# A change to a kernel

A Trainium2 kernel in Tile. Each change is traced through the code before it is run; then its result is given, and at the end why.

## The inputs

From the reference program:

~~~python
D_MODEL = 1024
BATCH = 1
SEQ = 512
DEPTH = 1
HEAD_DIM = 64
ROPE_DIM = HEAD_DIM // 4
ROPE_THETA = 500000.0
NORM_EPS = 1e-6
ATTN_SCALE = HEAD_DIM ** -0.5
NSA_HEADS = 8
NSA_GROUPS = 2
NSA_REP = NSA_HEADS // NSA_GROUPS
CMP_LEN = 32
CMP_STRIDE = 16
CMP_HIDDEN = 256
SEL_BLOCK = 64
SEL_TOPN = 8
WINDOW = 512
WIN_QBLOCK = 128
NSA_QCHUNK = 64
MOBA_HEADS = 8
MOBA_BLOCK = 256
MOBA_TOPK = 3
MOBA_QCHUNK = 16
PAD_MULT = 256
D_FF = ((-(-8 * D_MODEL // 3)) + 255) // 256 * 256
PLE_DIM = 256
IN_SPLITS = ((NSA_HEADS * HEAD_DIM,) + (NSA_GROUPS * HEAD_DIM,) * 6 + (3 * NSA_HEADS,)
             + (MOBA_HEADS * HEAD_DIM,) * 3 + (D_MODEL, D_MODEL))
IN_COLS = sum(IN_SPLITS)
IN_CUTS = tuple(int(c) for c in np.cumsum(IN_SPLITS)[:-1])
kernel_name = 'hybrid_nsa_moba_swiglu_ple'
_drawn_inputs = setup_inputs
def setup_inputs(seed: int = 0) -> dict:
    key = jax.random.key(seed)
    ks = jax.random.split(key, 25)
    def normal(k, shape, scale):
        return jax.random.normal(k, shape, jnp.float32) * scale
    def gain(k, n):
        return 1.0 + 0.1 * jax.random.normal(k, (DEPTH, n), jnp.float32)
    L, dh = DEPTH, HEAD_DIM
    nsa_w, moba_w = NSA_HEADS * dh, MOBA_HEADS * dh
    return {
        'x': normal(ks[0], (BATCH, SEQ, D_MODEL), 1.0),
        'p': normal(ks[1], (DEPTH, BATCH, SEQ, PLE_DIM), 1.0),
        'positions': jnp.tile(jnp.arange(SEQ, dtype=jnp.int32)[None, :], (BATCH, 1)),
        'g_mix': gain(ks[2], D_MODEL),
        'w_in': normal(ks[3], (L, D_MODEL, IN_COLS), D_MODEL ** -0.5),
        'nsa_q_gain': gain(ks[4], dh),
        'nsa_kc_gain': gain(ks[5], dh),
        'nsa_ks_gain': gain(ks[6], dh),
        'nsa_kw_gain': gain(ks[7], dh),
        'nsa_pe_k': normal(ks[8], (L, CMP_LEN, dh), 0.1),
        'nsa_pe_v': normal(ks[9], (L, CMP_LEN, dh), 0.1),
        'nsa_ck_w1': normal(ks[10], (L, CMP_LEN * dh, CMP_HIDDEN), (CMP_LEN * dh) ** -0.5),
        'nsa_ck_w2': normal(ks[11], (L, CMP_HIDDEN, dh), CMP_HIDDEN ** -0.5),
        'nsa_cv_w1': normal(ks[12], (L, CMP_LEN * dh, CMP_HIDDEN), (CMP_LEN * dh) ** -0.5),
        'nsa_cv_w2': normal(ks[13], (L, CMP_HIDDEN, dh), CMP_HIDDEN ** -0.5),
        'moba_q_gain': gain(ks[14], dh),
        'moba_k_gain': gain(ks[15], dh),
        'w_up_nsa': normal(ks[16], (L, nsa_w, D_MODEL), nsa_w ** -0.5),
        'w_up_moba': normal(ks[17], (L, moba_w, D_MODEL), moba_w ** -0.5),
        'w_out': normal(ks[18], (L, D_MODEL, D_MODEL), D_MODEL ** -0.5),
        'g_ffn': gain(ks[19], D_MODEL),
        'w_ffn_in': normal(ks[20], (L, D_MODEL, 2 * D_FF), D_MODEL ** -0.5),
        'w_ffn_out': normal(ks[21], (L, D_FF, D_MODEL), D_FF ** -0.5),
        'g_ple': gain(ks[22], D_MODEL),
        'w_ple_gate': normal(ks[23], (L, D_MODEL, D_MODEL), D_MODEL ** -0.5),
        'w_ple_proj': normal(ks[24], (L, PLE_DIM, D_MODEL), PLE_DIM ** -0.5),
    }
def setup_inputs(seed=0):
    import zlib
    import numpy as np
    out = dict(_drawn_inputs(seed))
    spreads = {}
    factors = {'nsa_q_gain': 7.878,
     'nsa_kc_gain': 8.0,
     'nsa_ks_gain': 8.0,
     'nsa_kw_gain': 8.0,
     'nsa_pe_k': 8.0,
     'nsa_pe_v': 4.021,
     'moba_q_gain': 7.311,
     'moba_k_gain': 7.804,
     'g_ple': 3.466}
    for name, (base, spread) in spreads.items():
        noise = np.random.default_rng([zlib.crc32(name.encode()), seed]).standard_normal(out[name].shape)
        drawn = base * np.exp(spread * noise) if base else spread * noise
        out[name] = __import__('jax').numpy.asarray(drawn.astype(out[name].dtype))
    for name, factor in factors.items():
        out[name] = (out[name] * factor).astype(out[name].dtype)
    return out
~~~

## The kernel

This version passes the check below. Parts that the changes do not touch are left out, as marked.

~~~python
from contextlib import ExitStack, nullcontext
import numpy as np
import concourse.bass as bass
import concourse.tile as tile
from concourse import mybir
from concourse._compat import with_exitstack
from concourse.masks import make_identity
F32 = mybir.dt.float32
F32R = mybir.dt.float32r
I32 = mybir.dt.int32
AF = mybir.ActivationFunctionType
OP = mybir.AluOpType
AX = mybir.AxisListType
PSUM = bass.MemoryType.PSUM
S = 512
D = 1024
KT = D // 128
QT = S // 128
DH = 64
# ... lines 20 to 26 stand in the diff
CH = 256
BIG = 1.0e30
WARM = 10
BIG_BUFS = 33
FILL_RATE = (0.95, 0.65, 80)
BEFORE_UM = 3
SCALE = "vvva"
INV_FREQ = [float.fromhex(v) for v in (
    "0x1.0000000000000p+0", "0x1.8d275e0000000p-3", "0x1.3411900000000p-5", "0x1.ddee9c0000000p-8",
    "0x1.72ba440000000p-10", "0x1.1f91f00000000p-12", "0x1.be21880000000p-15", "0x1.5a0f4e0000000p-17")]
def split_two_pi():
    from fractions import Fraction
    rest = Fraction(6283185307179586476925286766559, 10 ** 30)
    parts = []
    for _ in range(6):
        e = 0
        while rest * 2 ** e < 32:
            e += 1
        q = int(rest * 2 ** e)
        parts.append(float(Fraction(q, 2 ** e)))
        rest -= Fraction(q, 2 ** e)
    return parts
# ... lines 49 to 76 stand in the diff
            self.nc.vector.tensor_sub(l[:, a:b], t[:, a:b], h[:, a:b].bitcast(F32))
            yield
    def split(self, upto):
        while self.n_split < min(upto, len(self.units)):
            run(self.parts())
    def ahead(self):
        self.split(self.n_get + 2)
    def get(self, key):
        i = self.n_get
        assert self.units[i][0] == key, (self.units[i][0], key)
        self.n_get += 1
        self.split(i + self.depth)
        self.load(i + 6)
        return self.done.pop(i)
def run(gen):
    for _ in gen:
        pass
def weave(main, side, ratio=1.0, later=None, turn=0):
    acc, alive = 0.0, True
    for n, _ in enumerate(main):
        acc += ratio if later is None or n < turn else later
        while acc >= 1.0 and alive:
            acc -= 1.0
            try:
                next(side)
            except StopIteration:
                alive = False
        yield
    if alive:
        yield from side
def delay(gen, n):
    for _ in range(n):
        yield
    yield from gen
def chain(*gens):
    for g in gens:
        yield from g
def ordered(pattern, **gens):
    for c in pattern:
        if c != ".":
            next(gens[c], None)
        yield
    for g in gens.values():
        run(g)
def steps(gen, n):
    for _ in range(n):
        next(gen, None)
class Slabs:
    def __init__(self, make, name, dt=F32R):
        self.make, self.name, self.dt, self.tiles = make, name, dt, {}
    def tile(self, i):
        if i not in self.tiles:
            self.tiles[i] = self.make(f"{self.name}{i}", self.dt)
        return self.tiles[i]
    def __getitem__(self, k):
        return self.tile(k // 2)[:, k % 2, :]
@with_exitstack
def hybrid_kernel(ctx: ExitStack, tc: tile.TileContext, a, out):
    nc = tc.nc
    cp = ctx.enter_context(tc.tile_pool(name="cp", bufs=1))
    big = ctx.enter_context(tc.tile_pool(name="big", bufs=BIG_BUFS))
    wp = ctx.enter_context(tc.tile_pool(name="wp", bufs=3))
    pp = ctx.enter_context(tc.tile_pool(name="pp", bufs=3))
    sp = ctx.enter_context(tc.tile_pool(name="sp", bufs=5))
    ps = ctx.enter_context(tc.tile_pool(name="ps", bufs=1, space=PSUM))
# ... lines 142 to 147 stand in the diff
        return t.rearrange("p a b -> p (a b)")
    def slabs(name, dt=F32R):
        return Slabs(t4, name, dt)
    def t2(name, dt=F32):
        return sp.tile([128, 512], dt, name=name, tag="t2")
    def t5(name, dt=F32):
        return pp.tile([128, 1280], dt, name=name, tag="t5")
    def bank(name, tag, dt=F32):
        return ps.tile([128, 512], dt, name=name, tag=tag, bufs=2)
    def four(name, tags):
        return [bank(f"{name}{t}", tags[t // 2]) for t in range(QT)]
    def small(name, shape, dt=F32, bufs=2):
        return sp.tile(shape, dt, name=name, tag=name.rstrip("0123456789_"), bufs=bufs)
    def mixed(*names):
        for i in range(4):
            for nm in names:
                yield (nm, i), a[nm][i], {"cb": 512, "cc": 560}.get(nm, 1024)
    units = [*mixed("qm")]
    units += [(("kvc", i), a["kvc"][i], 1024) for i in range(2)]
    units += [*mixed("km", "k1"), *mixed("cb"), *mixed("v1", "qn"), *mixed("cc"), *mixed("vm")]
# ... lines 168 to 183 stand in the diff
    gv = cp.tile([128, 3, KT], F32, name="gv")
    A.dma_start(gv, a["gv"])
    pos_i = cp.tile([128, 5], I32, name="pos_i")
    A.dma_start(pos_i, a["pos"])
    xin = slabs("xin", F32)
    xh, xl = slabs("xh"), slabs("xl")
    def norm_split(src, gain, h, l):
        return (A.activation(h, src, AF.Copy, scale=gain).ins,
                V.scalar_tensor_tensor(l, src, gain, h.bitcast(F32), op0=OP.mult, op1=OP.subtract).ins)
    ssum = cp.tile([128, 512], F32, name="ssum")
    def add_square(src, first):
        if first:
            A.activation(ssum, src, AF.Square)
        else:
            q = t2("sqx")
            A.activation(q, src, AF.Square)
            G.tensor_tensor(ssum, ssum, q, op=OP.add)
    ones = cp.tile([128, 128], F32, name="ones")
    V.memset(ones, 1.0)
    wb = bank("warm", "v")
    for _ in range(WARM):
        T.matmul(wb[:, 0:128], ones, ones, start=True, stop=True)
    for kt in range(KT):
        nc.sync.dma_start(xin[kt], a["xT"][kt])
        if kt in (0, 3, 5):
            W.load(W.n_raw + 1)
    first = W.parts()
    next(first)
    for kt in range(KT):
        in_order = norm_split(xin[kt], gv[:, 0, kt:kt + 1], xh[kt], xl[kt])
        if kt == 0:
            with tc.issue_after(in_order[0]):
                next(first)
    xn = [t4(f"xn{tt}", F32) for tt in range(QT)]
    sq = cp.tile([128, QT], F32, name="sq")
    for tt in range(QT):
        nc.sync.dma_start(flat(xn[tt]), a["xN"][tt])
        A.activation(flat(xn[tt]), flat(xn[tt]), AF.Square, accum_out=sq[:, tt:tt + 1])
    hg = cp.tile([128, 6, 16], F32, name="hg")
    nc.sync.dma_start(hg, a["hg"].rearrange("(o h) d -> o h d", o=1).broadcast_to([128, 6, 16]))
    kg = cp.tile([128, 6], F32, name="kg")
    nc.sync.dma_start(kg[0:64], a["hgT"])
    pe = cp.tile([128, 2, 16], F32, name="pe")
    nc.sync.dma_start(pe, a["pe"])
    ident = cp.tile([128, 128], F32, name="ident")
    make_identity(nc, ident)
    identr = cp.tile([128, 128], F32R, name="identr")
    V.tensor_copy(identr, ident)
    pos_sum = cp.tile([64, 64], F32, name="pos_sum")
    V.tensor_copy(pos_sum, ident[0:64, 0:64])
    G.affine_select(pos_sum, pos_sum, pattern=[[0, 64]], base=-31, channel_multiplier=1,
                    compare_op=OP.not_equal, fill=1.0)
    half_neg = cp.tile([128, 32], F32, name="half_neg")
# ... lines 237 to 246 left out
        G.affine_select(t, t, pattern=[[128, t.shape[1]], [-16, NCMP]], base=-31, channel_multiplier=1,
                        compare_op=OP.is_ge, fill=f)
    cs2 = cp.tile([128, 5, 16], F32, name="cs2")
    sn2 = cp.tile([128, 5, 16], F32, name="sn2")
    def rope_tables():
# ... lines 252 to 267 left out
        ab = small("rb_", [128, 5, 8], bufs=1)
# ... lines 269 to 274 left out
    def rms_stats(name, tags="ss", sums=None):
        if sums is None:
            sums = bank(name + "b", tags[0])[:, :QT]
            for i in range(QT):
                T.matmul(sums[:, i:i + 1], ssum[:, i * 128:(i + 1) * 128], ones[:, 0:1], start=True, stop=True)
        ms = small("ms_", [128, QT])
        V.tensor_scalar(ms, sums, 1.0 / D, EPS, op0=OP.mult, op1=OP.add)
        rn = cp.tile([128, QT], F32, name=name + "rn")
        G.tensor_tensor(rn, ms, half_neg[:, :QT], op=OP.pow)
        rhn = cp.tile([128, QT], F32, name=name + "rh")
        V.tensor_scalar(rhn, rn, 0.5, None, op0=OP.mult)
        c = bank(name + "c", tags[1])
        dg = t2("dg")
        for i in range(QT):
            V.tensor_scalar(dg[:, i * 128:(i + 1) * 128], ident, rhn[:, i:i + 1], None, op0=OP.mult)
            T.matmul(c[:, i * 128:(i + 1) * 128], ones, dg[:, i * 128:(i + 1) * 128], start=True, stop=True)
        rb = cp.tile([128, 512], F32, name="rb", tag="rb", bufs=1)
        V.tensor_copy(rb, c)
        return rb, rn, rhn
    def natural(nm, n, banks):
        for u in range(4):
            wh, wl = W.get((nm, u))
            for tt in range(QT):
                sl = slice(tt * 128, (tt + 1) * 128)
                for j in range(2):
                    kt = 2 * u + j
                    h, l = xh[kt], xl[kt]
                    mh, ml = wh[:, j * n:(j + 1) * n], wl[:, j * n:(j + 1) * n]
# ... lines 303 to 308 left out
    def tmm(o, wh, wl, j, h, l, start, stop):
        sl = slice(j * 128, (j + 1) * 128)
        with tc.issue_after(anchors[-1]) if anchors else nullcontext():
            T.matmul(o, wh[:, sl], h, start=start, stop=False)
            T.matmul(o, wh[:, sl], l, start=False, stop=False)
            T.matmul(o, wl[:, sl], h, start=False, stop=stop)
    def ttile(key, o):
        wh, wl = W.get(key)
        for kt in range(KT):
            tmm(o, wh, wl, kt, xh[kt], xl[kt], kt == 0, kt == KT - 1)
            yield
    def head_norm(srcs, nh, np_, groups, rn=None, tt0=0, tables=None):
# ... lines 321 to 325 left out
        for g in groups:
# ... lines 327 to 330 left out
            ss, f = (small(nm, [128, 16])[p, :w] for nm in ("ss_", "hf_"))
# ... lines 332 to 362 left out
    tts = lambda tt: slice(tt * 128, (tt + 1) * 128)
    def split_turned(src, hl, gain):
        g = None if gain is None else gain[src[1]]
        x, hi, lo = src[0], hl[src[1]], hl[slice(64, 128) if src[1].start == 0 else slice(0, 64)]
# ... lines 367 to 402 left out
    nat = natural("qm", 512, qm_b)
# ... lines 404 to 410 left out
    G.affine_select(kgs, kgs, pattern=[[0, 6]], base=-16, channel_multiplier=1, compare_op=OP.is_ge, fill=1.0)
# ... lines 412 to 414 left out
    V.tensor_tensor(r20, rn0, rn0, op=OP.mult)
# ... lines 416 to 426 left out
    QM, KM, QN = slabs("QM"), slabs("KM"), slabs("QN")
# ... lines 428 to 448 left out
        V.scalar_tensor_tensor(kt_, o, 2.0, rb0, op0=OP.mult, op1=OP.mult)
# ... lines 450 to 472 left out
    def kv_chunk(banks, i, gi, tag):
        W.ahead()
        for tt in range(QT):
# ... lines 476 to 483 left out
        e, raw = (t2(nm).rearrange("p (k n) -> p k n", k=QT) for nm in ("kve", "kvr"))
        for tt in range(QT):
# ... lines 486 to 495 left out
    def hidden(nm, tag):
        o = bank(nm + "hid", tag)
        for u in range(4):
            wh, wl = W.get((nm + "1", u))
# ... lines 500 to 521 left out
    def cmp_kv(i, nm, tag):
# ... lines 523 to 526 left out
        th = t2("cth")[:, :128]
# ... lines 528 to 530 left out
        bv = th.rearrange("p (m c) -> p m c", m=2)
# ... lines 532 to 565 left out
    def cmp_scores():
        cd = t4("CD", F32)
        for half in range(2):
# ... lines 569 to 589 left out
            sv = s.rearrange("p (q h) -> p q h", q=2)
# ... lines 591 to 603 left out
    def beside(nat, ahead, after, side, wait):
        side = delay(side, wait)
# ... lines 606 to 621 left out
    side = ordered("fk.h.kh.c.hckh.c.c", f=finish(rest[1:]), h=heads(km_t, KM, "a", kg[:, 5:6]), c=cmp_kv(0, "k", "a"), k=kn)
# ... lines 623 to 626 left out
    side = ordered("ff", f=finish(rest))
# ... lines 628 to 631 left out
    side = ordered("khkhchch.c......kss.ss.ss.s.s", c=cmp_kv(1, "v", "a"), h=qn_h, k=kn, s=cmp_scores())
# ... lines 633 to 642 left out
    marks = []
    mark = cp.tile([128, 24], F32, name="mark")
    P_OFF = [0, 128, 384, 768]
    def attention(jobs):
# ... lines 647 to 649 left out
        def score(job, st, qts):
            b = bank("sb", "s")
            off = 0
            for qt in qts:
# ... lines 654 to 660 left out
                V.tensor_tensor_reduce(out=p, in0=o, in1=big_mask[:, 512 - n:512], op0=OP.add, op1=OP.min,
                                       scale=1.0, scalar=3.0e38, accum_out=st["m"][:, qt:qt + 1])
# ... lines 663 to 677 left out
        def turn(job, st, kbs):
            b = bank("pt", "b")
            off = 0
            for kb in kbs:
                st["off", kb] = off
                for qt in range(kb, QT):
                    last = T.transpose(b[:, off:off + 128],
# ... lines 685 to 696 left out
        def apply(job, st, kb):
# ... lines 698 to 700 left out
            cols = slice(st["off", kb], st["off", kb] + S - kb * 128)
# ... lines 702 to 711 left out
        for i in range(len(jobs) + 2):
# ... lines 713 to 736 left out
            if prev:
                turn(*prev, (1, 3))
                yield
                turn(*prev, (2,))
                apply(*prev, 0)
                yield
                apply(*prev, 1)
                apply(*prev, 3)
                yield
            old, prev = prev, cur
        anchors.clear()
    YM, YN = [slabs("YMh"), slabs("YMl")], [slabs("YNh"), slabs("YNl")]
    def k_of(src, name, j):
        return lambda: swap(src(), name, A), lambda: (src()[:, j, :], swaps[name][:, j, :])
    jobs = []
    for h in range(8):
        i, hh = divmod(h, 4)
        prep, k = k_of(lambda h=h: KM.tile(h // 2), f"M{h // 2}", h % 2)
        jobs.append(dict(h=h, first=True, last=True, q=QM[h], prep=prep, k=k, dst=YM, gate=None, cmp=None,
                         v=lambda kb, i=i, hh=hh: VM[i][kb // 2][:, kb % 2, hh]))
    for h in range(8):
        g = h // 4
        for kind in range(2):
            prep, k = k_of(lambda kind=kind: KN[kind], f"N{kind}", g)
            jobs.append(dict(h=h, first=kind == 0, last=kind == 1, q=QN[h], prep=prep, k=k, dst=YN,
                             gate=ginv[:, :, 3 * h + 1 + kind], cmp=(VC[:, h, :], g),
                             v=lambda kb, kind=kind, g=g: VN[kind][:, kb, g, :]))
    def up(nm, Y, done):
        for i in range(4):
            wh, wl = W.get((nm, i))
            os = []
            for j in range(2):
                o = bank(nm + "o", "a")
                os.append(o)
                for kt in range(4):
                    tmm(o, wh, wl, j * 4 + kt, Y[0][kt], Y[1][kt], kt == 0, kt == 3)
                    yield
                done(2 * i + j, o)
    def up_moba_done(o, b):
        t = GT[8 + o]
        V.scalar_tensor_tensor(t, t, 1.0, b, op0=OP.add, op1=OP.mult)
    VMt = [[t4(f"VM{i}{k}") for k in range(2)] for i in range(2)]
    VM = [[flat(VMt[i][k]).rearrange("p (k h d) -> p k h d", k=2, d=128) for k in range(2)] for i in range(2)]
    vm_b = four("vm", "sv")
    nat = natural("vm", 512, vm_b)
    att = attention(jobs)
    for n in range(16):
        next(nat)
        next(side, None)
        if n >= 12:
            tt = n - 12
# ... lines 788 to 809 stand in the diff
        V.scalar_tensor_tensor(ta, ta, 1.0, b, op0=OP.add, op1=OP.mult)
        G.tensor_tensor(ta, ta, tb, op=OP.add)
        A.activation(MH[o], ta, AF.Copy)
        V.tensor_sub(ML[o], ta, MH[o].bitcast(F32))
    for i in range(4):
        wh, wl = W.get(("un", i))
        os = [bank("uno", "ab"[j]) for j in range(2)]
        for kts in ((range(3), range(3, 4)) if i == 0 else (range(4),)):
            for j in range(2):
                for kt in kts:
# ... lines 820 to 851 stand in the diff
        j = len(ops[nm])
        h, l = (flat(t4(f"{nm}{x}{j}")) for x in "hl")
        c = cols(j)
# ... lines 855 to 976 stand in the diff
    def nat(w):
        n = w.shape[1]
        return f(w.reshape(4, 2, 128, n).transpose(0, 2, 1, 3).reshape(4, 128, 2 * n))
    def tra(w):
        k, m = w.shape
        return f(w.reshape(k // 128, 128, m // 128, 128).transpose(2, 1, 0, 3).reshape(m // 128, 128, k))
    def grp(t, n):
        m, p, k = t.shape
# ... lines 985 to 992 stand in the diff
    hg = np.concatenate([i[n] for n in ("nsa_q_gain", "nsa_kc_gain", "nsa_ks_gain", "nsa_kw_gain",
                                        "moba_q_gain", "moba_k_gain")], axis=0)
    def pet(p):
        return p[0].reshape(16, 2, DH).transpose(1, 2, 0).reshape(128, 16)
    return dict(
        xT=f(i["x"][0].T.reshape(KT, 128, S)),
        xN=f(i["x"][0].reshape(QT, 128, D)),
        pT=f(i["p"][0, 0].T.reshape(2, 128, S)),
        pos=f(pos5),
        gv=f(np.stack([i[n][0].reshape(KT, 128).T for n in ("g_mix", "g_ffn", "g_ple")], axis=1)),
        hg=f(hg[:, 0:16]),
        hgT=f(hg.T),
        pe=f(np.stack([pet(i["nsa_pe_k"]), pet(i["nsa_pe_v"])], axis=1)),
        qn=nat(w[:, 0:512]),
        kvc=tra(w[:, 512:768]),
        cb=nat(w[:, 768:1024]),
        cc=nat(w[:, 1024:1304]),
        qm=nat(w[:, 1304:1816]),
        km=nat(w[:, 1816:2328]),
        vm=nat(w[:, 2328:2840]),
        ga=tra(w[:, g0:g0 + 2048]),
        k1=f(i["nsa_ck_w1"][0].reshape(4, 4, 128, CH).transpose(0, 2, 1, 3).reshape(4, 128, 4 * CH)),
        v1=f(i["nsa_cv_w1"][0].reshape(4, 4, 128, CH).transpose(0, 2, 1, 3).reshape(4, 128, 4 * CH)),
# ... lines 1016 to 1026 stand in the diff
    from concourse.bass_utils import run_bass_kernel_spmd
    arrays = layout({k: np.asarray(v) for k, v in inputs.items()})
# ... lines 1029 to 1037 stand in the diff
~~~

## The check

Each version is built for the chip and then run in the instruction-level simulator with its race detector on. The run must end, and the outputs must be finite and agree with the reference within bounds. A version can fail by a data race, a semaphore race, a deadlock, NaN or inf, wrong values, a read of memory that it has not written, or a refusal by the build. The simulator fills memory that was never written with NaN and refuses most reads of bytes that still belong to an earlier tile. Tile gives a tile its slot at its first write; tiles of one tag take their slots in the order in which the code first writes them, while other ready work may be reordered; a deadlock over slots is found when the kernel is built.

## Change 1, to the kernel above

~~~diff
--- before.py
+++ after.py
@@ -20,7 +20,10 @@
 DFF = 2816
 NF = DFF // 128
 HF = NF // 2
-FQ = 4 * HF * 128
+FQ = HF * 512
+NP = NF // 2
+IQ = NP * 1024
+I_SUMS = [(i * 2048, min(IQ, (i + 1) * 2048)) for i in range(6)]
 F_ORDER = ("f11", "f12", "fs2", "fs1", "fs3", "fs4", "f22")
 EPS = 1e-6
 NCMP = 32
@@ -49,28 +52,43 @@
 class Weights:
     def __init__(self, nc, pool, units):
         self.nc, self.pool, self.units = nc, pool, units
-        self.raw, self.done = {}, {}
+        self.raw, self.done, self.kept = {}, {}, {}
         self.n_raw = self.n_split = self.n_get = 0
         self.depth = 2
     def load(self, upto):
         while self.n_raw < min(upto, len(self.units)):
             i = self.n_raw
-            src, n = self.units[i][1], self.units[i][2]
-            t = self.pool.tile([128, 1024], F32, name=f"wr{i}", tag="wr", bufs=3)
+            self.n_raw += 1
+            key, src, n, how = self.unit(i)
+            if src is None:
+                continue
+            make = self.other if how.get("keep") else self.raw_tile
+            t = make(f"wr{i}")
             for a, b in self.pieces(i, n):
                 self.nc.sync.dma_start(t[:, a:b], src[:, a:b])
             self.raw[i] = t
-            self.n_raw += 1
+    def unit(self, i):
+        u = self.units[i]
+        return u if len(u) == 4 else (*u, {})
+    def raw_tile(self, name):
+        return self.pool.tile([128, 1024], F32, name=name, tag="wr", bufs=3)
+    def half_tiles(self, i):
+        return [self.pool.tile([128, 1024], F32R, name=f"w{x}{i}", tag=f"w{x}", bufs=4) for x in "hl"]
     def pieces(self, i, n):
         return [(0, n // 2), (n // 2, n)] if i == 0 else [(0, n)]
     def parts(self):
         i = self.n_split
         self.load(i + 1)
         self.n_split += 1
-        n = self.units[i][2]
-        t = self.raw.pop(i)
-        h = self.pool.tile([128, 1024], F32R, name=f"wh{i}", tag="wh", bufs=4)
-        l = self.pool.tile([128, 1024], F32R, name=f"wl{i}", tag="wl", bufs=4)
+        key, src, n, how = self.unit(i)
+        if src is None:
+            t, more = (self.kept.pop(k) for k in how["sum"])
+            self.nc.vector.tensor_tensor(t[:, :n], t[:, :n], more[:, :n], op=OP.add)
+        else:
+            t = self.raw.pop(i)
+        if how.get("keep"):
+            self.kept[key] = t
+        h, l = how["tiles"](i) if "tiles" in how else self.half_tiles(i)
         self.done[i] = (h, l)
         for a, b in self.pieces(i, n):
             self.nc.scalar.activation(h[:, a:b], t[:, a:b], AF.Copy)
@@ -142,6 +160,8 @@
     dp = ctx.enter_context(tc.tile_pool(name="dp", bufs=1, space=bass.MemoryType.DRAM))
     V, A, G, T = nc.vector, nc.scalar, nc.gpsimd, nc.tensor
     fs = {nm: dp.tile([128, FQ], F32, name=nm) for nm in ("fs1", "fs2", "fs3", "fs4")}
+    gs = {nm: dp.tile([128, IQ], F32, name=nm) for nm in ("gs1", "gs3")}
+    ppd = [dp.tile([128, D], F32, name=f"ppd{i}") for i in range(QT)]
     def t4(name, dt=F32R):
         return big.tile([128, 2, 512], dt, name=name, tag="t4")
     def flat(t):
@@ -168,16 +188,26 @@
     units += [(("ga", i), a["ga"][i], 1024) for i in (*range(8, 16), *range(BEFORE_UM))]
     units += [(("um", i), a["um"][i], 1024) for i in range(4)]
     units += [(("ga", i), a["ga"][i], 1024) for i in range(BEFORE_UM, 8)]
-    for nm, c in (("un", 4), ("wo", 8), ("fi", 44)):
-        units += [((nm, i), a[nm][i], 1024) for i in range(c)]
+    units += [(("un", i), a["un"][i], 1024) for i in range(4)]
+    units += [((f"wo{n}", i), a[f"wo{n}"][i], 1024) for n in range(2) for i in range(3)]
+    units += [((f"wo{n}", 3), a[f"wo{n}"][3], 1024) for n in range(2)]
+    units += [(("pj", i), a["pj"][i], 1024) for i in range(2)]
+    for p in range(NP):
+        for nm, src in (("g11", a["g11"]), ("s1", gs["gs1"]), ("s2", ("s1", "g11")), ("g12", a["g12"]),
+                        ("s3", gs["gs3"]), ("s4", ("s2", "g12")), ("g22", a["g22"])):
+            if isinstance(src, tuple):
+                units.append(((nm, p), None, 1024, dict(sum=[(k, p) for k in src], keep=nm == "s2")))
+            else:
+                units.append(((nm, p), src[:, p * 1024:(p + 1) * 1024], 1024, dict(keep=nm in ("g11", "s1", "g12"))))
     for nm in F_ORDER:
         src = fs[nm] if nm in fs else a[nm]
         for i in range(6):
             n = 1024 if i < 5 else FQ - 5120
             units.append(((nm, i), src[:, i * 1024:i * 1024 + n], n))
-    units += [(("pj", i), a["pj"][i], 1024) for i in range(2)]
-    units += [(("pg", i), a["pg"][i], 1024) for i in range(8)]
+    more_halves = dict(tiles=lambda i: [flat(t4(f"w{x}{i}")) for x in "hl"])
+    units += [((f"pg{n}", i), a[f"pg{n}"][i], 1024, more_halves if n == 0 else {}) for n in range(2) for i in range(4)]
     W = Weights(nc, wp, units)
+    W.other = lambda name: t5(name)[:, :1024]
     warm = cp.tile([128, 1], F32, name="warm")
     V.memset(warm, 0.0)
     A.activation(warm, warm, AF.Sin)
@@ -788,22 +818,33 @@
             for i in range(2):
                 put_v(vm_b[tt][:, i * 256:(i + 1) * 256], rn0[:, tt:tt + 1], VM[i][tt // 2][:, tt % 2])
     run(nat)
-    def weight_sums():
-        def parts(dst, src, **kw):
-            for i in range(4):
-                c = slice(i * HF * 128, (i + 1) * HF * 128)
-                with tc.issue_after(marks[-1]):
-                    G.dma_start(fs[dst][:, c], (fs[src] if src in fs else a[src])[:, c], **kw)
-                yield
-        for dst, base in (("fs1", "f21"), ("fs3", "f21"), ("fs2", "f11"), ("fs4", "f12")):
-            yield from parts(dst, base)
-        for dst, more in (("fs1", "f22"), ("fs3", "f11"), ("fs2", "fs1"), ("fs4", "fs2")):
-            yield from parts(dst, more, accum_op=OP.add)
+    def transfer(dst, src, **kw):
+        with tc.issue_after(marks[-1]):
+            G.dma_start(dst, src, **kw)
+    def in_sums():
+        for c0, c1 in I_SUMS:
+            c = slice(c0, c1)
+            for dst in ("gs1", "gs3"):
+                transfer(gs[dst][:, c], a["g21"][:, c])
+                yield
+            for dst, more in (("gs1", "g22"), ("gs3", "g11")):
+                transfer(gs[dst][:, c], a[more][:, c], accum_op=OP.add)
+                yield
+    def out_sums():
+        parts = [slice(i * HF * 128, (i + 1) * HF * 128) for i in range(4)]
+        for dst, base in (("fs1", "f21"), ("fs2", "f11"), ("fs3", "f21"), ("fs4", "f12")):
+            for c in parts:
+                transfer(fs[dst][:, c], a[base][:, c])
+                yield
+        for dst, more in (("fs1", "f22"), ("fs2", "fs1"), ("fs3", "f11"), ("fs4", "fs2")):
+            for c in parts:
+                transfer(fs[dst][:, c], (fs[more] if more in fs else a[more])[:, c], accum_op=OP.add)
+                yield
     fill = chain(gates(8, 16), gates(0, BEFORE_UM), up("um", YM, up_moba_done), gates(BEFORE_UM, 8))
     steps(fill, 4)
     steps(att, 1)
     steps(fill, 4)
-    run(weave(weave(weave(att, fill, *FILL_RATE), side, 0.2), delay(weight_sums(), 8), 0.2))
+    run(weave(weave(weave(att, fill, *FILL_RATE), side, 0.2), delay(in_sums(), 6), 0.2))
     MH, ML = slabs("MH"), slabs("ML")
     def up_nsa_done(o, b):
         ta, tb = GT[o], GT[8 + o]
@@ -820,32 +861,101 @@
                     tmm(os[j], wh, wl, j * 4 + kt, YN[0][kt], YN[1][kt], kt == 0, kt == 3)
         for j in range(2):
             up_nsa_done(2 * i + j, os[j])
-    X2 = slabs("X2", F32)
-    for i in range(4):
-        nc.sync.dma_start(X2.tile(i), a["xT"][2 * i:2 * i + 2].rearrange("k p t -> p k t"))
-    xh, xl = slabs("x2h"), slabs("x2l")
-    def residual(o, b, scale, gi):
-        t = X2[o]
-        V.scalar_tensor_tensor(t, b, scale, t, op0=OP.mult, op1=OP.add)
-        norm_split(t, gv[:, gi, o:o + 1], xh[o], xl[o])
-        add_square(t, o == 0)
-    w01 = [W.get(("wo", o)) for o in range(2)]
-    b01 = [bank("wob", "sv"[o]) for o in range(2)]
-    for kts in (range(6), range(6, 8)):
-        for o in range(2):
-            for kt in kts:
-                tmm(b01[o], *w01[o], kt, MH[kt], ML[kt], kt == 0, kt == 7)
-    for o in range(2):
-        residual(o, b01[o], 0.5, 1)
-    for o in range(2, 8):
-        wh, wl = W.get(("wo", o))
-        b = bank("wob", "ab"[o % 2])
-        for kt in range(8):
-            tmm(b, wh, wl, kt, MH[kt], ML[kt], kt == 0, kt == 7)
-        residual(o, b, 0.5, 1)
+    X2 = [flat(t4(f"X2{tt}", F32)) for tt in range(QT)]
+    for tt in range(QT):
+        nc.sync.dma_start(X2[tt], a["xN"][tt])
+    seen = set()
+    def mm(o, b, sth, stl, mh, ml, stop):
+        T.matmul(o, sth, mh, start=b.name not in seen, stop=False, skip_group_check=True)
+        seen.add(b.name)
+        T.matmul(o, sth, ml, start=False, stop=False, skip_group_check=True)
+        T.matmul(o, stl, mh, start=False, stop=stop, skip_group_check=True)
+    def normed(c, name):
+        ss, rn = (small(f"{nm}_", [128, 2]) for nm in ("xs", "xr"))
+        xs = [flat(t4(f"{name}{tt}", F32)) for tt in (2 * c, 2 * c + 1)]
+        for i in range(2):
+            A.activation(xs[i], X2[2 * c + i], AF.Square, accum_out=ss[:, i:i + 1])
+        V.tensor_scalar(ss, ss, 1.0 / D, EPS, op0=OP.mult, op1=OP.add)
+        G.tensor_tensor(rn, ss, half_neg[:, :2], op=OP.pow)
+        for i in range(2):
+            A.activation(xs[i], X2[2 * c + i], AF.Copy, scale=rn[:, i:i + 1])
+        return xs
+    def turned_x(xs, tag, put):
+        for u in range(4):
+            b = bank("tx", tag)
+            for j in range(2):
+                for i in range(2):
+                    T.transpose(b[:, j * 256 + i * 128:j * 256 + i * 128 + 128],
+                                xs[i][:, (2 * u + j) * 128:(2 * u + j) * 128 + 128], ident)
+            for j in range(2):
+                put(2 * u + j, b[:, j * 256:j * 256 + 256])
+    wob = [four("wo0", "sv"), four("wo1", "ab")]
+    def wo_part(n, u, w, tt):
+        for j in range(2):
+            kt = 2 * u + j
+            mh, ml = (x[:, j * 512:(j + 1) * 512] for x in w)
+            mm(wob[n][tt], wob[n][tt], MH[kt][:, tts(tt)], ML[kt][:, tts(tt)], mh, ml, kt == 7)
+    for n in range(2):
+        for u in range(3):
+            w = W.get((f"wo{n}", u))
+            for tt in range(QT):
+                wo_part(n, u, w, tt)
+    w3 = [W.get((f"wo{n}", 3)) for n in range(2)]
+    B = [[flat(t4(f"B{k}{c}", F32)) for c in range(2)] for k in range(2)]
+    op = {}
+    def split_x(nm, src):
+        h, l = op[nm] = [flat(t4(f"x{nm}{x}")) for x in "hl"]
+        A.activation(h, src, AF.Copy)
+        V.tensor_sub(l, src, h.bitcast(F32))
+    def put_b(c):
+        def put(kt, src):
+            A.activation(B[kt // 4][c][:, kt % 4 * 256:kt % 4 * 256 + 256], src, AF.Copy, scale=gv[:, 1, kt:kt + 1])
+        return put
+    xs = [None, None]
+    for tt in range(QT):
+        for n in range(2):
+            wo_part(n, 3, w3[n], tt)
+        for n in range(2):
+            x = X2[tt][:, n * 512:(n + 1) * 512]
+            V.scalar_tensor_tensor(x, wob[n][tt], 0.5, x, op0=OP.mult, op1=OP.add)
+        if tt % 2:
+            xs[tt // 2] = normed(tt // 2, "xs")
+    turned_x(xs[0], "b", put_b(0))
+    split_x("11", B[0][0])
+    split_x("21", B[1][0])
+    pin = t4("pin", F32)
+    nc.sync.dma_start(pin, a["pT"].rearrange("k p t -> p k t"))
+    PIh, PIl = t4("PIh"), t4("PIl")
+    A.activation(PIh, pin, AF.Copy)
+    V.tensor_sub(PIl, pin, PIh.bitcast(F32))
+    def pj_part(n):
+        w = W.get(("pj", n))
+        for tt in range(QT):
+            b = bank("pjb", "va"[tt % 2])
+            for kt in range(2):
+                mh, ml = (x[:, kt * 512:(kt + 1) * 512] for x in w)
+                mm(b, b, PIh[:, kt, tts(tt)], PIl[:, kt, tts(tt)], mh, ml, kt == 1)
+            t = t2("pps")
+            A.activation(t, b, AF.Copy)
+            nc.sync.dma_start(ppd[tt][:, n * 512:(n + 1) * 512], t)
+    pj_part(0)
+    pj_part(1)
+    turned_x(xs[1], "b", put_b(1))
+    t1x, t2x = (flat(t4(f"x{nm}", F32)) for nm in ("t1", "t2"))
+    V.tensor_tensor(t1x, B[0][0], B[0][1], op=OP.subtract)
+    split_x("t1", t1x)
+    V.tensor_tensor(B[0][1], B[1][1], B[0][1], op=OP.subtract)
+    V.scalar_tensor_tensor(t2x, B[0][0], -1.0, B[0][1], op0=OP.mult, op1=OP.subtract)
+    split_x("t2", t2x)
+    split_x("t3", B[0][1])
+    split_x("22", B[1][1])
+    V.scalar_tensor_tensor(B[1][0], t2x, -1.0, B[1][0], op0=OP.mult, op1=OP.subtract)
+    split_x("t4", B[1][0])
     HB = {}
-    for nm in ("11", "12", "21", "22"):
-        HB[nm] = [t4(f"H{nm}{j}", F32).rearrange("p a b -> p (a b)") for j in range(3)]
+    def hb(c, j):
+        if (c, j) not in HB:
+            HB[c, j] = flat(t4(f"H{c}{j}", F32))
+        return HB[c, j]
     cols = lambda j: slice(0, 1024 if j < 2 else (HF - 8) * 256)
     ops = {nm: [] for nm in F_ORDER}
     def split_op(nm, src):
@@ -855,122 +965,148 @@
         A.activation(h[:, c], src[:, c], AF.Copy)
         V.tensor_sub(l[:, c], src[:, c], h[:, c].bitcast(F32))
         ops[nm].append((h, l))
-    def combos(j):
+    def in_product(key, p, b, nm):
+        w = W.get((key, p))
+        h, l = op[nm]
+        for q in range(2):
+            for kt in range(4):
+                wh, wl = (x[:, (q * 4 + kt) * 128:(q * 4 + kt) * 128 + 128] for x in w)
+                xh, xl = (x[:, kt * 256:kt * 256 + 256] for x in (h, l))
+                o = b[:, q * 256:q * 256 + 256]
+                T.matmul(o, wh, xh, start=b.name not in seen, stop=False, skip_group_check=True)
+                seen.add(b.name)
+                T.matmul(o, wh, xl, start=False, stop=False, skip_group_check=True)
+                T.matmul(o, wl, xh, start=False, stop=kt == 3, skip_group_check=True)
+    def copied(b, name):
+        t = t2(name)
+        A.activation(t, b, AF.Copy)
+        return t
+    def gated(g, b):
+        th = t2("th")
+        V.tensor_tensor(g, g, b, op=OP.add)
+        A.activation(th, g, AF.Tanh, scale=0.5)
+        V.scalar_tensor_tensor(g, th, 1.0, g, op0=OP.add, op1=OP.mult)
+    def put_h(c, p, z, u):
+        if p == 5:
+            for q in range(2):
+                V.tensor_tensor(hb(f"{q + 1}{c}", 2)[:, 512:768], z[:, q * 256:q * 256 + 256], u[:, q * 256:q * 256 + 256], op=OP.mult)
+        else:
+            r, kt = divmod(2 * (p if p < 5 else p - 6), 10)
+            r = p // 6
+            V.tensor_tensor(hb(f"{r + 1}{c}", kt // 4)[:, kt % 4 * 256:kt % 4 * 256 + 512], z, u, op=OP.mult)
+    sums = out_sums()
+    mark2 = cp.tile([128, NP], F32, name="mark2")
+    for p in range(NP):
+        X, Y, Z = bank("fx", "s"), bank("fy", "v"), bank("fz", "a")
+        in_product("g11", p, X, "11")
+        gl = copied(X, "gl")
+        in_product("s1", p, Z, "t1")
+        uh = copied(Z, "uh")
+        in_product("s2", p, X, "t2")
+        gh = copied(X, "gh")
+        in_product("g12", p, Y, "21")
+        gated(gl, Y)
+        in_product("s3", p, X, "t3")
+        V.tensor_tensor(uh, X, uh, op=OP.add)
+        in_product("s4", p, Z, "22")
+        gated(gh, Z)
+        put_h(2, p, gh, uh)
+        in_product("g22", p, X, "t4")
+        put_h(1, p, gl, X)
+        marks.append(G.tensor_copy(mark2[:, p:p + 1], gh[:, 0:1]).ins)
+        steps(sums, 4)
+        if p == 8:
+            split_op("f11", hb("11", 0))
+    for j in (1, 2):
+        split_op("f11", hb("11", j))
+    for j in range(3):
+        split_op("f12", hb("21", j))
+    run(sums)
+    T1, T2 = {}, {}
+    def first(j):
         c = cols(j)
-        b11, b12, b21, b22 = (HB[nm][j][:, c] for nm in ("11", "12", "21", "22"))
-        t1, t2_ = (flat(t4(f"T{x}{j}", F32)) for x in "12")
-        def first():
-            V.tensor_tensor(t1[:, c], b11, b12, op=OP.subtract)
-            V.tensor_tensor(b12, b22, b12, op=OP.subtract)
-            V.scalar_tensor_tensor(t2_[:, c], b11, -1.0, b12, op0=OP.mult, op1=OP.subtract)
-            split_op("fs2", t2_)
-        def last():
-            V.scalar_tensor_tensor(b21, t2_[:, c], -1.0, b21, op0=OP.mult, op1=OP.subtract)
-        return first, last, t1
-    for m in range(NF):
-        bg, bu = bank("fg", "a"), bank("fu", "b")
-        if m == 0:
-            w0 = W.get(("fi", 0))
-            w1 = W.get(("fi", 1))
-            for kt in range(7):
-                tmm(bg, *w0, kt, xh[kt], xl[kt], kt == 0, False)
-            for kt in range(7):
-                tmm(bu, *w1, kt, xh[kt], xl[kt], kt == 0, False)
-            tmm(bg, *w0, 7, xh[7], xl[7], False, True)
-            tmm(bu, *w1, 7, xh[7], xl[7], False, True)
-            rb1, _, _ = rms_stats("st1")
-        else:
-            for b, i in ((bg, 0), (bu, 1)):
-                wh, wl = W.get(("fi", 2 * m + i))
-                for kt in range(KT):
-                    tmm(b, wh, wl, kt, xh[kt], xl[kt], kt == 0, kt == KT - 1)
-        zg, th, u = t2("zg"), t2("th"), t2("u")
-        V.tensor_tensor(zg, bg, rb1, op=OP.mult)
-        A.activation(th, zg, AF.Tanh)
-        V.scalar_tensor_tensor(u, bu, 2.0, rb1, op0=OP.mult, op1=OP.mult)
-        V.scalar_tensor_tensor(zg, th, 1.0, zg, op0=OP.add, op1=OP.mult)
-        r, kt = divmod(m, HF)
-        j, k = divmod(kt, 4)
-        for c in range(2):
-            t = slice(c * 256, (c + 1) * 256)
-            G.tensor_tensor(HB[f"{r + 1}{c + 1}"][j][:, k * 256:(k + 1) * 256], zg[:, t], u[:, t], op=OP.mult)
-        if k == 3 or kt == HF - 1:
-            split_op(("f11", "f12")[r], HB[f"{r + 1}1"][j])
-    more = [combos(j) for j in range(3)]
-    prepare = [lambda j=j: more[j][0]() for j in range(3)]
-    prepare += [lambda j=j: split_op("fs1", more[j][2]) for j in range(3)]
-    prepare += [lambda j=j: split_op("fs3", HB["12"][j]) for j in range(3)]
-    prepare += [lambda j=j: split_op("fs4", HB["22"][j]) for j in range(3)]
-    prepare += [more[j][1] for j in range(3)]
-    prepare += [lambda j=j: split_op("f22", HB["21"][j]) for j in range(3)]
+        b11, b12, b22 = (hb(nm, j)[:, c] for nm in ("11", "12", "22"))
+        T1[j], T2[j] = (flat(t4(f"T{x}{j}", F32)) for x in "12")
+        V.tensor_tensor(T1[j][:, c], b11, b12, op=OP.subtract)
+        V.tensor_tensor(b12, b22, b12, op=OP.subtract)
+        V.scalar_tensor_tensor(T2[j][:, c], b11, -1.0, b12, op0=OP.mult, op1=OP.subtract)
+        split_op("fs2", T2[j])
+    def last(j):
+        b21 = hb("21", j)[:, cols(j)]
+        V.scalar_tensor_tensor(b21, T2[j][:, cols(j)], -1.0, b21, op0=OP.mult, op1=OP.subtract)
+    prepare = [lambda j=j: first(j) for j in range(3)]
+    prepare += [lambda j=j: split_op("fs1", T1[j]) for j in range(3)]
+    prepare += [lambda j=j: split_op("fs3", hb("12", j)) for j in range(3)]
+    prepare += [lambda j=j: split_op("fs4", hb("22", j)) for j in range(3)]
+    prepare += [lambda j=j: last(j) for j in range(3)]
+    prepare += [lambda j=j: split_op("f22", hb("21", j)) for j in range(3)]
     FX, FY, FZ = ([bank(f"f{t}{i}", t) for i in range(2)] for t in "sva")
-    seen = set()
     def product(nm, banks):
-        w = None
-        for n in range(4 * HF):
-            o, kt = divmod(n, HF)
-            if n % 8 == 0:
-                w = W.get((nm, n // 8))
-                if n and prepare:
-                    prepare.pop(0)()
-            b = banks[o // 2]
-            h, l = (t[:, kt % 4 * 256:kt % 4 * 256 + 256] for t in ops[nm][kt // 4])
-            c = b[:, o % 2 * 256:o % 2 * 256 + 256]
-            wh, wl = (t[:, n % 8 * 128:n % 8 * 128 + 128] for t in w)
-            for i, (x, y) in enumerate(((wh, h), (wh, l), (wl, h))):
-                T.matmul(c, x, y, start=b.name not in seen, stop=kt == HF - 1 and i == 2, skip_group_check=True)
-                seen.add(b.name)
-    def add_to(row, hi, banks, op):
-        for i in range(2):
-            t = X2.tile(2 * row + i)[:, :, 256 * hi:256 * hi + 256]
-            V.tensor_tensor(t, t, banks[i].rearrange("p (o t) -> p o t", o=2), op=op)
-    xh, xl = slabs("x3h"), slabs("x3l")
-    def row_done(row):
-        for o in range(4 * row, 4 * row + 4):
-            norm_split(X2[o], gv[:, 2, o:o + 1], xh[o], xl[o])
-            add_square(X2[o], o == 0)
+        for u in range(6):
+            w = W.get((nm, u))
+            if u and prepare:
+                prepare.pop(0)()
+            for j in range(2 if u < 5 else 1):
+                kt = 2 * u + j
+                mh, ml = (x[:, j * 512:(j + 1) * 512] for x in w)
+                for t in range(2):
+                    h, l = (x[:, kt % 4 * 256 + t * 128:kt % 4 * 256 + t * 128 + 128] for x in ops[nm][kt // 4])
+                    mm(banks[t], banks[t], h, l, mh, ml, kt == HF - 1)
+    def add_to(row, c, banks, scale):
+        for t in range(2):
+            x = X2[2 * c + t][:, row * 512:(row + 1) * 512]
+            V.scalar_tensor_tensor(x, banks[t], scale, x, op0=OP.mult, op1=OP.add)
+    X3h, X3l = ([[flat(t4(f"x3{x}{c}{k}")) for k in range(2)] for c in range(2)] for x in "hl")
+    def put_x3(c):
+        def put(kt, src):
+            s_ = slice(kt % 4 * 256, kt % 4 * 256 + 256)
+            h, l = X3h[c][kt // 4][:, s_], X3l[c][kt // 4][:, s_]
+            A.activation(h, src, AF.Copy, scale=gv[:, 2, kt:kt + 1])
+            V.scalar_tensor_tensor(l, src, gv[:, 2, kt:kt + 1], h.bitcast(F32), op0=OP.mult, op1=OP.subtract)
+        return put
     product("f11", FX)
-    add_to(0, 0, FX, OP.add)
+    add_to(0, 0, FX, -0.5)
     product("f12", FY)
-    add_to(0, 0, FY, OP.add)
+    add_to(0, 0, FY, -0.5)
     product("fs2", FX)
-    add_to(0, 1, FX, OP.add)
+    add_to(0, 1, FX, -0.5)
     product("fs1", FZ)
-    add_to(1, 1, FZ, OP.subtract)
+    add_to(1, 1, FZ, 0.5)
     product("fs3", FX)
-    add_to(1, 1, FX, OP.subtract)
+    add_to(1, 1, FX, 0.5)
     product("fs4", FZ)
-    add_to(0, 1, FZ, OP.add)
-    row_done(0)
+    add_to(0, 1, FZ, -0.5)
+    x3 = normed(1, "x3s")
     product("f22", FX)
-    add_to(1, 0, FX, OP.subtract)
-    row_done(1)
-    pin = t5("pin")[:, :1024].rearrange("p (k t) -> p k t", k=2)
-    nc.sync.dma_start(pin, a["pT"].rearrange("k p t -> p k t"))
-    PIh, PIl = t4("PIh"), t4("PIl")
-    A.activation(PIh, pin, AF.Copy)
-    V.tensor_sub(PIl, pin, PIh.bitcast(F32))
-    PP = slabs("PP", F32)
-    for i in range(2):
-        wh, wl = W.get(("pj", i))
-        for j in range(4):
-            b = bank("pjb", "bv"[j % 2])
-            for kt in range(2):
-                tmm(b, wh, wl, 2 * j + kt, PIh[:, kt, :], PIl[:, kt, :], kt == 0, kt == 1)
-            A.activation(PP[4 * i + j], b, AF.Copy)
-    rb2, _, _ = rms_stats("st2")
-    for o in range(8):
-        wh, wl = W.get(("pg", o))
-        b = bank("pgb", "ab"[o % 2])
-        z, y = t2("pz"), t2("po")
-        for c in ([slice(0, 512)] if o < 7 else [slice(0, 256), slice(256, 512)]):
-            for kt in range(KT):
-                tmm(b[:, c], wh, wl, kt, xh[kt][:, c], xl[kt][:, c], kt == 0, kt == KT - 1)
-            V.tensor_tensor(z[:, c], b[:, c], rb2[:, c], op=OP.mult)
-            A.activation(z[:, c], z[:, c], AF.Tanh)
-            V.scalar_tensor_tensor(z[:, c], z[:, c], 1.0, PP[o][:, c], op0=OP.add, op1=OP.mult)
-            V.scalar_tensor_tensor(y[:, c], z[:, c], 0.5, X2[o][:, c], op0=OP.mult, op1=OP.add)
-            nc.sync.dma_start(out[o][:, c], y[:, c])
+    turned_x(x3, "b", put_x3(1))
+    add_to(1, 0, FX, 0.5)
+    PP = [flat(t4(f"PP{tt}", F32)) for tt in range(QT)]
+    for tt in (2, 3, 0, 1):
+        nc.sync.dma_start(PP[tt], ppd[tt])
+    wg = {}
+    for c in (1, 0):
+        for n in range(2):
+            bs = [bank("pgb", "va"[n]) for _ in range(2)]
+            for u in range(4):
+                if c == 1:
+                    wg[n, u] = W.get((f"pg{n}", u))
+            for t in range(2):
+                tt = 2 * c + t
+                parts = [slice(0, 512)] if (c, n, t) != (0, 1, 1) else [slice(0, 256), slice(256, 512)]
+                z, y = t2("pz"), t2("po")
+                for s_ in parts:
+                    for kt in range(KT):
+                        mh, ml = (x[:, kt % 2 * 512 + s_.start:kt % 2 * 512 + s_.stop] for x in wg[n, kt // 2])
+                        k_ = slice(kt % 4 * 256 + t * 128, kt % 4 * 256 + t * 128 + 128)
+                        mm(bs[t][:, s_], bs[t], X3h[c][kt // 4][:, k_], X3l[c][kt // 4][:, k_], mh, ml, kt == 7)
+                    o = slice(n * 512 + s_.start, n * 512 + s_.stop)
+                    A.activation(z[:, s_], bs[t][:, s_], AF.Tanh, scale=0.5)
+                    V.scalar_tensor_tensor(z[:, s_], z[:, s_], 1.0, PP[tt][:, o], op0=OP.add, op1=OP.mult)
+                    V.scalar_tensor_tensor(y[:, s_], z[:, s_], 0.5, X2[tt][:, o], op0=OP.mult, op1=OP.add)
+                    nc.sync.dma_start(out[tts(tt), o], y[:, s_])
+        if c == 1:
+            x3 = normed(0, "x3s")
+            turned_x(x3, "b", put_x3(0))
 def layout(i):
     f = lambda t: np.ascontiguousarray(t)
     c = f
@@ -985,8 +1121,9 @@
         return f(t.reshape(m // n, n, p, k).transpose(0, 2, 1, 3).reshape(m // n, p, n * k))
     w = i["w_in"][0]
     g0 = 1304 + 1536
-    fi = tra(i["w_ffn_in"][0])
-    fo = i["w_ffn_out"][0].reshape(2, HF, 128, 2, 4, 128)
+    fi = i["w_ffn_in"][0].reshape(2, 4, 128, 2, NP, 2, 128)
+    fo = i["w_ffn_out"][0].reshape(NF, 128, 2, 512)
+    fo = fo[[*range(11), *range(12, 22), 11]].reshape(2, HF, 128, 2, 512)
     pos = i["positions"][0]
     cend = np.minimum(np.arange(NCMP) * 16 + 31, S - 1)
     pos5 = np.concatenate([pos.reshape(QT, 128).T, np.tile(pos[cend], 4)[:, None]], axis=1)
@@ -1016,11 +1153,11 @@
         w2=f(np.stack([i[n][0].reshape(2, 128, DH) for n in ("nsa_ck_w2", "nsa_cv_w2")]).transpose(2, 0, 1, 3)),
         un=grp(tra(i["w_up_nsa"][0]), 2),
         um=grp(tra(i["w_up_moba"][0]), 2),
-        wo=tra(i["w_out"][0]),
-        fi=f(fi.reshape(2, NF, 128, D).transpose(1, 0, 2, 3).reshape(2 * NF, 128, D)),
-        **{f"f{r + 1}{k + 1}": f(fo[k, :, :, r].transpose(1, 2, 0, 3).reshape(128, FQ)) for r in range(2) for k in range(2)},
-        pj=grp(tra(i["w_ple_proj"][0]), 4),
-        pg=tra(i["w_ple_gate"][0]),
+        **{f"wo{n}": nat(i["w_out"][0][:, n * 512:(n + 1) * 512]) for n in range(2)},
+        **{f"g{r + 1}{k + 1}": f(fi[k, :, :, r].transpose(1, 2, 3, 0, 4).reshape(128, IQ)) for r in range(2) for k in range(2)},
+        **{f"f{r + 1}{k + 1}": f(fo[k, :, :, r].transpose(1, 0, 2).reshape(128, FQ)) for r in range(2) for k in range(2)},
+        pj=f(i["w_ple_proj"][0].reshape(2, 128, 2, 512).transpose(2, 1, 0, 3).reshape(2, 128, 1024)),
+        **{f"pg{n}": nat(i["w_ple_gate"][0][:, n * 512:(n + 1) * 512]) for n in range(2)},
     )
 def kernel(**inputs):
     import concourse.bacc as bacc
@@ -1029,9 +1166,8 @@
     nc = bacc.Bacc("TRN2", target_bir_lowering=False, num_devices=1, dynamic_dma_scratch_size=1024)
     args = {k: nc.dram_tensor(k, v.shape, mybir.dt.from_np(v.dtype), kind="ExternalInput").ap()
             for k, v in arrays.items()}
-    out = nc.dram_tensor("out", (KT, 128, S), F32, kind="ExternalOutput").ap()
+    out = nc.dram_tensor("out", (S, D), F32, kind="ExternalOutput").ap()
     with tile.TileContext(nc, schedule_with_timeline_sim=True) as tc:
         hybrid_kernel(tc, args, out)
     r = run_bass_kernel_spmd(nc, [arrays], core_ids=[0])
-    y = r.results[0]["out"].reshape(D, S).T
-    return np.ascontiguousarray(y).reshape(1, S, D)
+    return np.asarray(r.results[0]["out"]).reshape(1, S, D)
~~~

### Trace

1. Hunks in order.
   - Constants: `FQ = HF * 512`, `NP = 11`, `IQ = 11264`, six `I_SUMS` ranges.
   - `Weights`: a fourth unit field, `kept`, raw tiles through `other` (tag t5), halves through `how["tiles"]`.
   - DRAM tiles `gs1`, `gs3`, `ppd`.
   - Units: wo0/wo1, pj, seven units per `p`, six per F product, pg0/pg1.
   - `in_sums`/`out_sums` replace `weight_sums`.
   - Output projection in natural layout: eight banks on s, v, a, b; `X2` is four t4 tiles.
   - `normed`, `turned_x`, `B`, `op`, pj moved forward.
   - FFN input as seven products per `p` on banks X(s), Y(v), Z(a).
   - FFN output with token-stationary operands on FX, FY, FZ.
   - PLE gate, `out` as (512, 1024), host layout.

2. Sizes. 4·11·128 = 5632 = 11·512, so `FQ` is unchanged. `I_SUMS` ends with (10240, 11264). F units are five of 1024 and one of 512, and `product` takes one j at u=5. These agree.

3. Unit order. The gets are wo0 0-2, wo1 0-2, wo0 3, wo1 3, pj 0, pj 1, then g11, s1, s2, g12, s3, s4, g22 for each p. That matches the list, so the assert in `get` holds. `load` skips a `None` source after raising `n_raw`.

4. Could a load of `gs1` be traced before its sums? `weave` ends with `yield from side`, so all 24 transfers are traced before the first `W.get(("un", i))`. The last get before that reaches only five units on, into un and wo. For `fs2`, `steps(sums, 4)` finishes 32 transfers in eight trips, and its first load comes during f12. `fs2 += fs1` follows `fs1 += f22`. Both orders are closed.

5. Kept tiles. s2 pops s1 and g11, adds into s1's tile after s1's halves are traced, and keeps it. s4 pops s2 and g12. Three t5 slots hold g11, s1, g12. The next g11 (unit 7) is loaded at get(2), after `split(4)` traced the s2 sum. The next s1 (unit 8) is traced at get(3), before the s4 sum (split at get(4)). Is that a cycle? The s4 sum needs only s1's tile and g12, both loaded earlier, plus wh/wl slots freed by earlier matmuls. Nothing it needs stands behind unit 8, so the DMA only waits.

6. Input algebra. Let P1=g11·B11, Z=s1·(B11−B12)=P5, t2x=−(B11+B22−B12). X becomes P1, then P1+P6, then plus P7, then plus g22·T4. With the up row negated this is Winograd's scheme: gl=P1+P2, gh=(P1+P6)+(P5+s4·B22), uh=X+P5, the last X = the up half for tokens 0-255. Each copy is traced before the bank is accumulated further. In-place writes of `B[0][1]` and `B[1][0]` come after `split_x("11")` and `split_x("21")`, and `t1x` is formed before `B[0][1]` changes.

7. Scales. `gated` gives 2·silu and u is −up, so H = −2·silu·up. Row 0 uses −0.5; row 1 products carry another minus and use 0.5. The terms in `add_to` are (0,0): FX, FY; (0,1): P1+P6, then P5+P3; (1,1): P5, U3; (1,0): the last FX. All four are complete.

8. H placement. p=0: kt 0, columns 0:512. p=4: kt 8, tile 2, 0:512. p=5: blocks 10 and 11 go to tile 2, 512:768 of rows 1 and 2. p=10: kt 8 of row 2. The host order `[0..10, 12..21, 11]` puts block 11 last in half 1. `cols(2)` is 768, all written. At p=8, `hb("11", 0)` is full from p=0 and p=1.

9. Start flags. `start=b.name not in seen` clears a bank's bits on the first matmul; the q=1 half then overwrites, because the Trainium skill, on PSUM, says a matmul without `first_mm` overwrites where the bit is clear. Names repeat here ("fx", "pjb", "pgb"), where the earlier use had distinct ones. If `name` were the literal string, trip p=1 would add to stale sums. Whether the pool makes names unique is not on the page. Many live tiles share a name (both "pgb" banks, for instance, and "uno" in the passing code), which suggests a unique underlying name but does not prove it. This remains open.

10. t4 slots, 33. In the p loop: X2 4, `op` 14, H 12, and f11 j=0 adds 2: 32. After it: 4+12+6+6 = 28. In product f11, first(0) reaches 32 and leaves 31; f11 j=0 frees two, so first(1) reaches 33 and leaves 32. first(2)'s T2 tile waits for f11 j=1, freed by the u=3 matmuls, whose weights are split by `W.get` before `prepare.pop(0)()`. fs1(0) waits for u=4 and u=5, whose splits are also traced. fs1(1)'s low half needs f12 j=0 freed by f12 u=1; that unit's split is traced later but takes no t4 slot and is ready work, so it can go ahead. fs3 and fs4 wait likewise on f12 and fs2 tiles. No t4 write is a precondition of its own release.

11. Tail slots: X2 4, x3s 2, X3 8, PP 4, pg0 8, f22 6 give 32 at most. pg1 fills exactly the four wh/wl slots and no later unit needs one. t2: five tiles per trip in five slots, each released by code traced before its reuse.

12. Operand rules. Every vector instruction on a bank has a single PSUM input, `gated`, `put_h`, `add_to`, and `put_x3` with h in SBUF among them. The new GpSimd compute touches only ss, half_neg, rn, gh and mark2, all SBUF. Transposes are F32 into F32. Matmul outputs fit one bank. The last pg tile is split into 256-column parts; reading one part while the other is written shares a bank, which Tile's same-bank ordering serializes.

13. Layouts. wo and pg via `nat`: row (2u+j)·128+p, matching `kt // 2`, `kt % 2`. pj transposes to (n, p, k, 512). `fi[k,:,:,r]` gives (128, 11, 2, 4, 128), matching (q·4+kt)·128. `normed(1)` follows the last token-half-1 add; `normed(0)` follows `add_to(1, 0)`. `ppd` is written by pj and read into PP later, tracked as tiles. `x2 + 0.5·(tanh+1)·PP` is right.

14. Pools: additions are `mark2` and the xs/xr pairs, against four removed `rn`/`rh` tiles; growth is small. `marks[-1]` for `in_sums` rests on left-out lines in `attention`; its start moves from about 45 to about 35 attention steps, well past the first job.

15. Weighing. Algebra, layout, slots and load order all close. The riskiest new access is the kept t5 tile rewritten by the s2 sum, closed by the in-order `kept.pop` after the halves. The open point is name uniqueness. The forecast is a pass.

Verdict before the run: it passes the check (chance of passing: 77 in 100).

### Result

The version passed the check. It also gave the right result on a Trainium2 chip.

## Why change 1 passed

A near version deadlocked:

~~~text
DeadlockException: Deadlock detected!
Tile H210_6324 (needed by I-6325, InstTensorTensor from kernel.py::996) is waiting for a slot of tag 't4' of pool 'big' (bufs=33); all of that tag's slots are held by H110_4904, H111_5376, H112_5848, H120_4872, H121_5344, H122_5816, H212_6085, H220_6292, H222_6052, X20_4201, X21_4202, X22_4203, X23_4204, f11h0_5144, f11h1_5616, f11h2_6092, f11l0_5145, f11l1_5617, f11l2_6093, x11h_4515, x11l_4516, x21h_4519, x21l_4520, x22h_4666, x22l_4667, xt1h_4652, xt1l_4653, xt2h_4658, xt2l_4659, xt3h_4662, xt3l_4663, xt4h_4671, xt4l_4672.
[cut]
~~~

From that version to this one:

~~~diff
--- before.py
+++ after.py
@@ -1016,8 +1016,10 @@
         marks.append(G.tensor_copy(mark2[:, p:p + 1], gh[:, 0:1]).ins)
         steps(sums, 4)
-        if p in (1, 3, 5):
-            split_op("f11", hb("11", p // 2))
-        if p in (7, 9, 10):
-            split_op("f12", hb("21", (p - 6) // 2))
+        if p == 8:
+            split_op("f11", hb("11", 0))
+    for j in (1, 2):
+        split_op("f11", hb("11", j))
+    for j in range(3):
+        split_op("f12", hb("21", j))
     run(sums)
     T1, T2 = {}, {}
~~~

The easiest place to break was the t4 tag of pool `big`, `BIG_BUFS = 33`. During the `p` loop the 14 `op` halves stay live, because trip 10 still reads them; `X2` holds 4. The `H` tiles grow to 12. That is 30. The line `if p == 8: split_op("f11", hb("11", 0))` adds two, a peak of 32. The other five splits stand after the loop. By then every `in_product` that releases the `op` halves is already traced, so their slots can come free.

The near version split f11 at `p in (1, 3, 5)`. The message lists the holders: 9 `H`, 4 `X2`, 14 `x...` halves and 6 `f11` halves, exactly 33. It then needs H210, which `put_h` first writes at `p` = 6, a 34th tile. The f11 halves are read only by `product("f11")`, after the loop, and the `op` halves are needed to `p` = 10, so no holder can release. The rule, from the code and the message, is that a tile waits for a slot of its tag, and a wait that no holder can end is refused by the build.

The trace in hindsight. The forecast was right. Step 10 decided it: 4 + 14 + 12 + 2 = 32 in the loop, and its later slot counts recount correctly.

Step 3 through step 5 trace the weight units; step 5 has one false phrase: unit 7 loads "after `split(4)` traced the s2 sum". The sum is unit 2, so `split(3)` at get(1) traces it, one get earlier; the conclusion stands.

The result settles step 9's open doubt about repeated bank names: the `seen` flags give right sums, and the near message prints tile names with a distinct number on each. Step 14 rested on left-out lines of `attention` for `marks[-1]`; the pass covers that too.

To carry over. When a change moves where long-lived tiles of a shared tag are first written, count live tiles at each trip against `bufs`, and check that each holder's last reader is traced before, or can run without, the waiting write.
